# A change to a kernel

A Trainium2 kernel in raw Bass. Each change is traced through the code before it is run; then its result is given, and at the end why.

## The inputs

From the reference program:

~~~python
D_MODEL = 1024
BATCH = 1
SEQ = 256
DEPTH = 1
EPS = 1e-6
POOL_WINDOWS = (2, 4, 8, 16)
N_POOL_GROUPS = len(POOL_WINDOWS)
POOL_WIDTH = D_MODEL // 2
POOL_GC = POOL_WIDTH // N_POOL_GROUPS
HEAD_DIM = 64
N_Q_HEADS = (D_MODEL // 2) // HEAD_DIM
N_KV_HEADS = 2
GROUP = N_Q_HEADS // N_KV_HEADS
ATTN_WIDTH = N_Q_HEADS * HEAD_DIM
KV_WIDTH = N_KV_HEADS * HEAD_DIM
WINDOW = 128
BLOCK = 128
NEG_INF = -1e30
ROPE_THETA = 500000.0
ROT_DIM = HEAD_DIM // 4
N_BRANCHES = 2
GATE_WIDTH = N_BRANCHES * D_MODEL
IN_SPLITS = (POOL_WIDTH, POOL_WIDTH + ATTN_WIDTH, POOL_WIDTH + ATTN_WIDTH + KV_WIDTH,
             POOL_WIDTH + ATTN_WIDTH + 2 * KV_WIDTH)
IN_WIDTH = POOL_WIDTH + ATTN_WIDTH + 2 * KV_WIDTH + GATE_WIDTH
D_FF = 4 * D_MODEL
DEPTH_2 = 2
GRID_W = 64
CTX_LEN = 256
N_MIXERS = 3
FFN_HIDDEN = -(-8 * D_MODEL // (3 * 256)) * 256
CONV_WIDTH = 3
MLA_HEADS = D_MODEL // 64
MLA_Q_LORA = 3 * D_MODEL // 4
MLA_KV_LORA = D_MODEL // 4
MLA_NOPE = 64
MLA_ROPE = 32
def setup_inputs(seed=0):
    out = dict(first_inputs(seed))
    for name, value in second_inputs(seed + 1).items():
        if name != "x":
            out[name + "_2"] = value
    return out
def setup_inputs(seed=0):
    import zlib
    import numpy as np
    out = dict(_drawn_inputs(seed))
    spreads = {}
    factors = {'b_in': 3.151,
     'attn_sinks': 4.764,
     'ctx_2': 24.871,
     'norm_mix_g_2': 6.808,
     'norm_ffn_g_2': 64.0,
     'conv_b_2': 64.0,
     'mla_q_norm_g_2': 64.0,
     'mla_w_q_up_2': 10.459,
     'mla_kv_norm_g_2': 64.0,
     'mla_qn_nope_g_2': 64.0,
     'mla_qn_rope_g_2': 64.0,
     'mla_kn_nope_g_2': 64.0,
     'mla_kn_rope_g_2': 64.0,
     'c_ctx_2': 3.572,
     'mla_w_in_2': 2.849,
     'mla_w_kv_up_2': 2.822,
     'mla_w_out_2': 2.831}
    for name, (base, spread) in spreads.items():
        noise = np.random.default_rng([zlib.crc32(name.encode()), seed]).standard_normal(out[name].shape)
        drawn = base * np.exp(spread * noise) if base else spread * noise
        out[name] = jnp.asarray(drawn.astype(out[name].dtype))
    for name, factor in factors.items():
        out[name] = (out[name] * factor).astype(out[name].dtype)
    return out
~~~

## The kernel

This version passes the check below. Parts that the changes do not touch are left out, as marked.

~~~python
import contextlib
from collections import Counter
import concourse.bass as bass
import numpy as np
from concourse import mybir
P = 128
D = 1024
KT = D // P
SEQ = 256
NT = SEQ // P
CHUNK = 4096
COLS = 512
# ... lines 13 to 15 left out
POOL = 512
HEADS = 8
HD = 64
KVH = 2
IN_W = 3328
Q0, K0, V0, G0 = POOL, POOL + HEADS * HD, POOL + HEADS * HD + KVH * HD, POOL + HEADS * HD + 2 * KVH * HD
# ... lines 22 to 39 left out
def _stream():
# ... lines 41 to 50 left out
    first = [mod("mod_gate0", 0), mod("mod_gate0", 1), mod("mlp", 1), mod("mlp", 3), mod("mlp", 7), mod("mlp", 9)]
# ... lines 52 to 55 left out
    second = [mod("mlp", 13), mod("mlp", 15), mod("mlp", 19), mod("mlp", 21)] + [mod("ffn0", 4 * i + 1) for i in range(4)]
    second += [mod("mod_gate2", 0), mod("mod_gate2", 1), mod("mod_gate3", 0), mod("mod_gate3_half", 0)]
    for i in range(4):
        for j, at in enumerate((0, 2, 3)):
            out += [weight("ffn0", 4 * i + at), second[3 * i + j]]
# ... lines 61 to 97 left out
    def at(self, name, back=0):
        value = self.n[name] - back
        assert value >= 0, name
        if self.turn is not None and self.per.get(name):
            assert value > 0, name
            return self.turn * self.per[name] + value
        return value
    def step(self, name, k=1):
        self.n[name] += k
        return self.at(name)
# ... lines 108 to 117 left out
def build(nc, a, out):
# ... lines 119 to 121 left out
    def at(name, shape, offset, dtype=f32):
        return nc.alloc_sbuf_tensor_at(name, shape, dtype, offset=base + offset)
# ... lines 124 to 150 left out
    PH = -(-(M1 + 6 * K + 64 + 512 + 640 + 256) // ALIGN) * ALIGN
    END = nc.sbuf_usable_end - base
    assert PH + 48 * K <= END, (PH, END)
    proj = at("proj", [P, NT, IN_W], PH)
    w_pool = at("w_pool", [P, 4, P], PH + 26 * K)
    diff = at("diff", [P, 4, SEQ], PH + 28 * K)
# ... lines 157 to 161 left out
    ypool_hi = at("ypool_hi", [P, 4, SEQ], ACT0 + 8 * K, f32r)
    ypool_lo = at("ypool_lo", [P, 4, SEQ], ACT0 + 12 * K, f32r)
    yattn_hi = at("yattn_hi", [P, 4, SEQ], ACT0 + 24 * K, f32r)
    yattn_lo = at("yattn_lo", [P, 4, SEQ], ACT0 + 28 * K, f32r)
    pool_m = at("pool_m", [P, 4, 3, P], ACT0 + 24 * K)
# ... lines 167 to 234 left out
    S = nc.alloc_semaphore
# ... lines 236 to 241 left out
    pool_loaded = S("pool_loaded")
# ... lines 243 to 248 left out
    bias_loaded = S("bias_loaded")
# ... lines 250 to 254 left out
    gemm_done = S("gemm_done")
    gemm_read = S("gemm_read")
# ... lines 257 to 283 left out
    pool_lo = S("pool_lo")
# ... lines 285 to 319 left out
    with nc.Block() as block:
        @block.sync
        def _(sp):
            def slot_free(at):
                if at < 2:
                    return
                if STREAM[at - 2][3]:
                    sp.wait_ge(mod_done, MOD_AT.index(at - 2) + 1)
                else:
                    sp.wait_ge(lo_ready, 2 * (WEIGHT_AT.index(at - 2) + 1))
            def load_mla_in(i, slot):
                first, second = (a["mla_in"][c].rearrange("p (k n) -> p k n", k=KT) for c in range(2))
                dst = raw[:, slot, 0:KT * MLA_W].rearrange("p (k n) -> p k n", k=KT)
                if i == 0:
                    sp.dma_start(dst, first[:, :, 0:MLA_W]).then_inc(loaded[slot], 16)
                elif i == 1:
                    cut = COLS - MLA_W
                    sp.dma_start(dst[:, :, 0:cut], first[:, :, MLA_W:COLS]).then_inc(loaded[slot], 16)
                    sp.dma_start(dst[:, :, cut:MLA_W], second[:, :, 0:MLA_W - cut]).then_inc(rest_loaded[0], 16)
                else:
                    cut = MLA_W - ROPE
                    sp.dma_start(dst[:, :, 0:cut], second[:, :, COLS - cut:COLS]).then_inc(loaded[slot], 16)
                    sp.dma_start(dst[:, :, cut:MLA_W], a["w_pe"]).then_inc(rest_loaded[1], 16)
            for t in range(NT):
                sp.dma_start(x[:, t, :], a["x"][t * P:(t + 1) * P, :]).then_inc(x_loaded[t], 16)
            def spread_bias(c0, c1):
                return a["b_in"][c0:c1].rearrange("(o n) -> o n", o=1).to_broadcast([P, c1 - c0])
            for i, (section, k, width, _) in enumerate(STREAM):
                slot_free(i)
                if section == "mla_in":
                    load_mla_in(k, i % 2)
                elif i == 0:
# ... lines 352 to 362 stand in the diff
            for t in range(NT):
                sp.wait_ge(x_ready, X_UPDATES - NT + 1 + t)
                sp.dma_start(out[t * P:(t + 1) * P, :], x[:, t, :]).then_inc(out_done, 16)
            sp.wait_ge(out_done, 16 * NT)
        @block.gpsimd
        def _(pool):
            def gate_bias(g, slots):
                src = a["mod_gate_b"][2 * g:2 * g + 2, :].rearrange("(o a) n -> o (a n)", o=1).to_broadcast([P, D])
                for k in slots:
                    pool.dma_start(gate[:, k, :], src).then_inc(gate_bias_loaded, 16)
            pool.wait_ge(gemm_done, UNITS_BEFORE_CONV)
            gate_bias(0, (0, 1))
            pool.wait_ge(x_ready, 6)
            gate_bias(1, (0, 1))
            pool.wait_ge(x_ready, 10)
            gate_bias(2, (0,))
            gate_bias(3, (1,))
            n = Count()
            def chained(ins):
                ins.then_inc(pe_chain, 1)
                pool.wait_ge(pe_chain, n.step("chain"))
            every = [P, 2 * NT, ROPE]
            pool.wait_ge(pe_rstd, 1)
            chained(pool.tensor_tensor(pe[:, :, :], pe[:, :, :],
                                       stat[:, RS + 8:RS + 12].rearrange("p (t o) -> p t o", o=1).to_broadcast(every), ALU.mult))
            chained(pool.tensor_tensor(pe[:, :, :], pe[:, :, :],
                                       row("kn_rope", ROPE).rearrange("p (o d) -> p o d", o=1).to_broadcast(every), ALU.mult))
            def parts(ap, k):
                return ap.rearrange("p t (a k d) -> p t a k d", a=2, k=2)[:, :, :, k, :]
            own = pe[:, 0:NT, :]
            turned_parts = pe_t[:, 0:NT, :]
# ... lines 394 to 399 left out
            pool.wait_ge(gemm_done, UNITS_BEFORE_MLA)
# ... lines 401 to 428 left out
        def _(te):
            n = Count()
            def chunk():
                n.step("chunk")
                split_half(1)
                return (n.n["chunk"] - 1) % 2
            def split_half(back):
                te.wait_ge(lo_ready, 2 * n.at("chunk") - back)
            def weights(s, j0, j1):
                return w_hi[:, s, j0:j1], w_lo[:, s, j0:j1]
# ... lines 439 to 443 left out
            def unit():
                n.step("unit")
                if n.n["unit"] > rot["banks"]:
                    te.wait_ge(gemm_read, n.at("unit", rot["banks"]))
                return bank[(n.n["unit"] - 1 - rot["first"]) % rot["banks"]]
            def product(dst, terms, second=None, also=None, before_last=None, pauses=None):
                for j, ((sh, sl), (mh, ml)) in enumerate(terms):
                    for signal, value in (pauses or {}).get(j, ()):
                        te.wait_ge(signal, value)
                    if before_last and j == len(terms) - 1:
                        before_last()
                    if j == second:
                        split_half(0)
                        if also:
                            also()
                    te.matmul(dst, sh, mh, start=(j == 0), stop=False)
                    te.matmul(dst, sh, ml, start=False, stop=False)
                    last = te.matmul(dst, sl, mh, start=False, stop=(j == len(terms) - 1))
                return last
            def product_parts(stationary, second=None):
                b = unit()
                for j, (sh, sl) in enumerate(stationary):
                    if j == second:
                        split_half(0)
                    te.matmul(b[:, :].rearrange("p (a t) -> p a t", a=2), sh, act_parts[:, :, 0, j, :], start=(j == 0), stop=False)
                    last = te.matmul(b[:, 0:SEQ], sl, act_hi[:, 0, j, :], start=False, stop=(j == len(stationary) - 1))
                last.then_inc(gemm_done, 1)
            def act_rows(tt, k):
                t = slice((tt % NT) * P, (tt % NT + 1) * P)
                return act_hi[:, tt // NT, k, t], act_lo[:, tt // NT, k, t]
# ... lines 474 to 498 left out
                    last = te.matmul(mod_ps[q:q + 32, :], cond[:, k, 6 - 2 * j:38 - 2 * j], raw[:, slot, k * COLS:(k + 1) * COLS],
                                     start=(j == 0 and k < 4), stop=(j == of - 1 and k >= 4))
                last.then_inc(mod_done, 1)
            def small_bank():
                n.step("small")
                if n.n["small"] > 1:
                    te.wait_ge(small_read, n.at("small", 1))
            def mod_turn():
                te.wait_ge(mod_row_ready, n.at("batch"))
                turn([mod_row[:, b * P:(b + 1) * P] for b in range(4)])
            def gate_rows(batch, half, q):
                te.wait_ge(sel_ready, 1)
                te.wait_ge(mod_row_ready, batch)
                small_bank()
                te.matmul(small[:, :], sel[:, 2 * half + q, :], mod_row[:, :], start=True, stop=True).then_inc(small_done, 1)
            te.wait_ge(tab_loaded, 16)
            for t in range(NT):
                te.wait_ge(x_loaded[t], 16)
                for half in range(2):
                    turn([x[:, t, (4 * half + j) * P:(4 * half + j + 1) * P] for j in range(4)])
            n.step("chunk")
            for t in range(NT):
                halves = {4 * half: [(norm_ready, n.step("norm"))] for half in range(2)}
                if t == 0:
                    for k, landed in ((0, (first_lo, 1)), (2, (lo_ready, 1)), (4, (first_lo, 2)), (6, (lo_ready, 2))):
                        halves[k] = halves.get(k, []) + [landed]
                b = unit()
                product(b[:, :], [(act_rows(t, k), weights(0, k * COLS, (k + 1) * COLS)) for k in range(KT)], pauses=halves).then_inc(gemm_done, 1)
            for width in (COLS, 256):
                s = chunk()
                for t in range(NT):
# ... lines 530 to 537 stand in the diff
                    d0, c0 = (g % 2) * SEQ, g * P
                    te.matmul(b[:, d0:d0 + P], proj[:, 0, c0:c0 + P], pool_m[:, g, 0, :], start=True, stop=True)
# ... lines 540 to 552 stand in the diff
                    turn([proj[:, t, Q0 + h * HD:Q0 + (h + 1) * HD] for h in range(4 * half, 4 * half + 4)])
            turn([proj[:, t, K0 + j * HD:K0 + (j + 1) * HD] for j in range(KVH) for t in range(NT)])
            rows_chunk()
            def scores(u):
                t, p = u // 4, u % 4
                nk = (t + 1) * P
                b = unit()
                for e in range(2):
                    last = te.matmul(b[:, e * nk:(e + 1) * nk], qT[:, 2 * p + e, t * P:(t + 1) * P], kT[:, p // 2, 0:nk],
                                     start=True, stop=True)
                last.then_inc(gemm_done, 1)
            def turn_probs(u):
                te.wait_ge(probs_ready, u + 1)
                turn([prob[:, u % 4, e, j * P:(j + 1) * P] for e in range(2) for j in range(u // 4 + 1)])
            def values(u, tr):
                t, p = u // 4, u % 4
                if p == 0:
                    small_bank()
                te.wait_ge(tr_read, tr)
                for e in range(2):
                    for j in range(t + 1):
# ... lines 574 to 586 stand in the diff
                scores(u)
            te.wait_ge(bias_rest_loaded, 48)
            for pair in range(2):
                b = unit()
                for g in (2 * pair, 2 * pair + 1):
                    last = te.matmul(b[:, (g % 2) * SEQ:(g % 2 + 1) * SEQ], w_pool[:, g, :], diff[:, g, :], start=True, stop=True)
                last.then_inc(gemm_done, 1)
# ... lines 594 to 604 stand in the diff
                                   weights(s, (4 * cb + k) * COLS, (4 * cb + k + 1) * COLS)) for k in range(4)],
                        second=0 if cb == 1 and t == 0 else None).then_inc(gemm_done, 1)
            def turn_merged(half, t):
                te.wait_ge(merged_ready, 2 * t + half + 1)
                turn([proj[:, t, G0 + (4 * half + j) * P:G0 + (4 * half + j + 1) * P] for j in range(4)])
                return n.n["tr"]
            def mix_unit(s, t, merged, second=None):
# ... lines 612 to 625 stand in the diff
            for cb, t in ((0, 0), (1, 0), (0, 1)):
                branch_unit(s, yattn_hi, yattn_lo, cb, t)
            first_half = turn_merged(0, 0)
            branch_unit(s, yattn_hi, yattn_lo, 1, 1)
            s_mix0 = chunk()
            merged_rows = [(first_half, turn_merged(1, 0))]
            mix_unit(s_mix0, 0, merged_rows[0], 4)
            merged_rows.append((turn_merged(0, 1), turn_merged(1, 1)))
            s_mix1 = chunk()
            mix_unit(s_mix1, 0, merged_rows[0], 4)
            mix_unit(s_mix0, 1, merged_rows[1])
            def turn_x(t):
                for half in range(2):
                    te.wait_ge(x_half_ready, 2 * t + half + 1)
                    turn([x[:, t, (4 * half + j) * P:(4 * half + j + 1) * P] for j in range(4)])
            turn_x(0)
            mix_unit(s_mix1, 1, merged_rows[1])
            def first_up():
                c = n.step("chunk")
                s = (c - 1) % 2
                units = []
                def tokens(t):
                    before = n.n["norm"]
                    n.step("norm", 2)
                    for f in range(4):
                        if t == 0:
                            units.append(unit())
                        for j in range(KT):
                            if f == 0 and j in (0, 4):
                                te.wait_ge(norm_ready, before + 1 + j // 4)
                                te.wait_ge(hi_ready, 2 * c - 1 + j // 4)
# ... lines 657 to 663 left out
                for f in range(4):
# ... lines 665 to 669 left out
                    last.then_inc(gemm_done, 1)
                n.step("hidden", 2)
            def up():
                s = chunk()
                for f in range(4):
                    product_parts([weights(s, j * COLS + f * P, j * COLS + (f + 1) * P) for j in range(KT)], second=4 if f == 0 else None)
                n.step("hidden", 2)
            def down():
                s = chunk()
                for t in range(NT):
                    b = unit()
                    product(b[:, :], [((h1_hi[:, j, t * P:(t + 1) * P], h1_lo[:, j, t * P:(t + 1) * P]),
                                       weights(s, j * COLS, (j + 1) * COLS)) for j in range(8)],
                            second=4 if t == 0 else None, also=hidden_split).then_inc(gemm_done, 1)
# ... lines 684 to 709 left out
            def conv_weights(s, part):
                return [weights(s, k * 384 + part * P, k * 384 + (part + 1) * P) for k in range(KT)]
            def conv_in():
                s = chunk()
                for part in (1, 2, 0):
                    b = unit()
                    product(b[:, :].rearrange("p (s t) -> p s t", s=2), [(w, moving(k)) for k, w in enumerate(conv_weights(s, part))],
                            second=5 if part == 1 else None).then_inc(gemm_done, 1)
# ... lines 718 to 720 left out
            s = chunk()
            for j, part in enumerate((1, 2, 0)):
                b = unit()
                product(b[:, SEQ:2 * SEQ], [(w, (act_hi[:, 1, k, :], act_lo[:, 1, k, :])) for k, w in enumerate(conv_weights(s, part))],
                        second=5 if part == 1 else None)
# ... lines 726 to 728 left out
            for j, part in enumerate((1, 2, 0)):
                product(bank[j][:, 0:SEQ], [(w, (act_hi[:, 0, k, :], act_lo[:, 0, k, :])) for k, w in enumerate(conv_weights(s, part))]
                        ).then_inc(gemm_done, 1)
# ... lines 732 to 747 left out
            def conv_out(s, tt, first):
                b = unit()
                q, t = tt // NT, slice((tt % NT) * P, (tt % NT + 1) * P)
                product(b[:, :], [((conv_hi[:, k, q, t], conv_lo[:, k, q, t]), weights(s, k * COLS, (k + 1) * COLS))
                                  for k in range(KT)], second=4 if tt == 0 else None,
                        before_last=last_feature if first else None).then_inc(gemm_done, 1)
# ... lines 754 to 762 left out
            s = chunk()
            for tt in range(2 * NT):
                conv_out(s, tt, tt == 0)
            s = chunk()
            norm_both(lambda tt: conv_out(s, tt, False), True)
            def gate_up(apart=False):
                s = chunk()
                for f in range(2):
                    for part in range(2):
                        b = unit()
                        cols_of = [weights(s, k * COLS + part * 256 + f * P, k * COLS + part * 256 + (f + 1) * P) for k in range(KT)]
                        half = 4 if f == part == 0 else None
                        if apart:
                            product(b[:, 0:SEQ], [(cols_of[k], (act_hi[:, 0, k, :], act_lo[:, 0, k, :])) for k in range(KT)], second=half)
                            if f == 0:
                                turn_rows(part)
                        else:
                            product(b[:, :].rearrange("p (s t) -> p s t", s=2), [(cols_of[k], moving(k)) for k in range(KT)],
                                    second=half).then_inc(gemm_done, 1)
                if apart:
                    mod_product(1, 2)
                    te.wait_ge(norm_ready, n.step("norm", 4))
                    for f in range(2):
                        for part in range(2):
                            cols_of = [weights(s, k * COLS + part * 256 + f * P, k * COLS + part * 256 + (f + 1) * P) for k in range(KT)]
                            product(bank[2 * f + part][:, SEQ:2 * SEQ], [(cols_of[k], (act_hi[:, 1, k, :], act_lo[:, 1, k, :])) for k in range(KT)]
                                    ).then_inc(gemm_done, 1)
                            gate_rows(4, f, part)
            def down0(s, kts, cb, tt):
                b = unit()
                q, t = tt // NT, slice((tt % NT) * P, (tt % NT + 1) * P)
                product(b[:, :], [((h2_hi[:, k, q, t], h2_lo[:, k, q, t]),
                                   weights(s, (kts * cb + k) * COLS, (kts * cb + k + 1) * COLS)) for k in range(kts)],
                        second=0 if cb == 1 and tt == 0 else None,
                        before_last=last_feature if cb == tt == 0 else None).then_inc(gemm_done, 1)
            def down0_all(kts=4):
                features(kts)
                s = chunk()
# ... lines 801 to 819 left out
            s = chunk()
# ... lines 821 to 824 left out
            def latent(c, s, tt, split_at=None):
                b = unit()
                first = 0 if tt < NT else MLA_W - KVL - ROPE
                product(b[:, first:MLA_W], [(act_rows(tt, k), weights(s, k * MLA_W + first, (k + 1) * MLA_W)) for k in range(KT)],
                        second=split_at).then_inc(gemm_done, 1)
            s_kv = chunk()
# ... lines 831 to 834 left out
            s_q0 = chunk()
# ... lines 836 to 841 left out
            s_q1 = chunk()
# ... lines 843 to 854 left out
            def project(j):
                if j in (0, NT):
                    held["slot"] = chunk()
# ... lines 858 to 865 left out
                if j < NT:
                    t = slice(j * P, (j + 1) * P)
                    last = product(b[:, 0:GH * QK], [((ql_hi[:, k, t], ql_lo[:, k, t]), weights(s, k * GH * QK, (k + 1) * GH * QK))
                                                     for k in range(QKT)], second=3 if j == 0 else None)
                else:
                    t = slice((j - NT) * P, (j - NT + 1) * P)
                    last = product(b[:, :], [((kvl_hi[:, k, t], kvl_lo[:, k, t]), weights(s, k * COLS, (k + 1) * COLS))
                                             for k in range(KVT)], second=1 if j == NT else None)
                last.then_inc(gemm_done, 1)
# ... lines 875 to 877 left out
            def mla_values(g, pair, dst, tr):
                t, p = pair // 2, pair % 2
                te.wait_ge(tr_read, tr)
                for j in range(4):
                    for e in range(2):
                        last = te.matmul(dst[VD * e:VD * (e + 1), p * SEQ + t * P:p * SEQ + (t + 1) * P], v_of[g % 2][:, j, 2 * p + e, :],
                                         prT[:, (2 * pair + e) % 4, j, :], start=(j == 0), stop=(j == 3))
# ... lines 885 to 947 left out
            def o_rows(first=False):
                s = chunk()
                for t in range(NT):
# ... lines 951 to 953 left out
                    product(b[:, :], [((o_hi[:, k, q], o_lo[:, (k + 2) % KT, q]), weights(s, k * COLS, (k + 1) * COLS)) for k in range(KT)],
                            second=4 if t == 0 else None).then_inc(gemm_done, 1)
# ... lines 956 to 960 left out
            def gate_up1():
                s = chunk()
                for f in range(2):
                    for part in range(2):
                        first = part * 256 + f * P
                        product_parts([weights(s, j * COLS + first, j * COLS + first + P) for j in range(KT)], second=4 if f == part == 0 else None)
                n.step("hidden", 2)
            def down1(p, kts, since):
                te.wait_ge(hidden_ready, n.at("hidden", since))
                s = chunk()
                for t in range(NT):
                    for cb in range(2):
                        b = unit()
                        product(b[:, :], [((h3_hi[:, p, k, t * P:(t + 1) * P], h3_lo[:, p, k, t * P:(t + 1) * P]),
                                           weights(s, (kts * cb + k) * COLS, (kts * cb + k + 1) * COLS)) for k in range(kts)],
                                second=0 if cb == 1 and t == 0 else None).then_inc(gemm_done, 1)
# ... lines 977 to 982 left out
            with n.loop(te, 2, chunk=6, unit=24, hidden=8):
# ... lines 984 to 988 left out
            assert n.n["chunk"] == WEIGHTS and n.n["mod"] == len(MOD_AT) and n.n["batch"] == 8
        @block.scalar
        def _(act):
            n = Count()
            def split(width=CHUNK, rest=None, halves=(0, 1)):
# ... lines 994 to 1006 left out
                if n.n["unit"]:
                    act.wait_ge(gemm_done, n.at("unit"))
# ... lines 1009 to 1043 left out
            def mod_copy(mods):
                n.step("batch")
                if n.n["batch"] > 1:
                    act.wait_ge(tr_done, n.at("mod_turned"))
                    if n.n["gate_rows"]:
                        act.wait_ge(small_done, n.at("gate_rows"))
                act.wait_ge(mod_done, n.step("mod", mods))
                act.activation(mod_row[:, :], mod_ps[:, :], ACT.Copy).then_inc(mod_row_ready, 1)
            def mod_turned():
                n.n["mod_turned"] = n.step("tr")
            act.dma_start(tab[:, :], a["tab"][:, 0:NTAB]).then_inc(tab_loaded, 16)
            act.dma_start(cols[:, :], a["cols"]).then_inc(cols_loaded, 16)
            act.dma_start(rows[:, :], a["rows"].rearrange("(o n) -> o n", o=1).to_broadcast([P, NROW])).then_inc(const_loaded, 16)
            act.wait_ge(cond_zero, 2)
            fetch_root_table()
            def first_quarter(j):
                act.wait_ge(first_quarter_loaded[j] if j < 3 else loaded[0], 16)
                first, end = FIRST_QUARTERS[j]
                act.activation(w_hi[:, 0, first:end], raw[:, 0, first:end], ACT.Copy).then_inc(hi_ready if j % 2 else first_hi, 1)
            scaled_hi([act_dst(act_hi, 0, 0, 0)])
            first_quarter(0)
            scaled_hi([act_dst(act_hi, 0, 1, 0)])
            for j in range(1, 4):
                first_quarter(j)
            n.step("split")
            for t in range(NT):
                roots([(x[:, t, :], xn[:, t, :], t)], D)
                n.step("rstd")
            scaled_hi([act_dst(act_hi, 0, half, 1) for half in range(2)])
            act.wait_ge(cols_loaded, 16)
            act.activation(cond[:, :, 6:8], col("cond", 0, 2 * KT).rearrange("p (k s) -> p k s", s=2), ACT.Silu).then_inc(cond_ready, 1)
# ... lines 1075 to 1081 stand in the diff
                    act.wait_ge(gemm_read, n.step("unit"))
                    g = proj[:, t, G0 + k * COLS:G0 + (k + 1) * COLS]
                    act.activation(g, g, ACT.Sigmoid).then_inc(gates_ready, 1)
            def exps(u):
                t, nk = u // 4, (u // 4 + 1) * P
                n.step("unit")
                act.wait_ge(negmax_ready, u + 1)
                if u >= 4:
                    act.wait_ge(tr_done, probs_turned[u - 4])
                for e in range(2):
                    last = act.activation(prob[:, u % 4, e, 0:nk], score[:, u % 2, e, 0:nk], ACT.Exp,
                                          bias=stat[:, NM + 2 * u + e:NM + 2 * u + e + 1],
                                          accum_out=stat[:, LS + 2 * u + e:LS + 2 * u + e + 1])
                last.then_inc(probs_ready, 1)
            probs_turned = {}
            def probs_out(first):
                for u in range(first, first + 4):
                    probs_turned[u] = n.step("tr")
                t = first // 4
# ... lines 1101 to 1106 stand in the diff
            exps(1)
            for pair in range(2):
                act.wait_ge(gemm_read, n.step("unit"))
                act.activation(ypool_hi[:, 2 * pair:2 * pair + 2, :], diff[:, 2 * pair:2 * pair + 2, :], ACT.Copy).then_inc(pool_hi, 1)
            exps(2)
            exps(3)
            gates_sigmoid(2)
            probs_out(0)
            for u in range(4, 8):
                exps(u)
            gates_sigmoid(3)
            probs_out(4)
            fetch_root_table()
            act.wait_ge(gemm_done, n.at("unit"))
            act.dma_start(g_post1[:, :], a["g_mix_post"].rearrange("(o n) -> o n", o=1).to_broadcast([P, D])).then_inc(post1_loaded, 16)
            split()
            n.step("unit", 4)
            for t in range(NT):
                plain_hi(yattn_hi[:, 0:4, t * P:(t + 1) * P])
            split()
            n.step("unit", 4)
            for half in range(2):
                plain_hi(act_dst(act_hi, 0, half, 0))
            split()
            for half in range(2):
                plain_hi(act_dst(act_hi, 0, half, 1))
            def mlp_root(t):
                act.wait_ge(gemm_read, n.at("unit", 1 - t))
                act.wait_ge(ff_eps_ready, 1)
                roots([(mlp[:, t, :], h1[:, 0, :, :].rearrange("p a b -> p (a b)"), t)], D, eps=FF_EPS + t)
# ... lines 1137 to 1142 left out
            def mixed_square(cb, t):
                act.wait_ge(gemm_done, n.step("unit"))
                act.wait_ge(ss_done, n.at("ss"))
                at = SS + t if cb else HALF_SS + t
                act.activation(diff[:, 2 * cb:2 * cb + 2, :].rearrange("p a b -> p (a b)"), bank[(n.n["unit"] - 1) % 4][:, :], ACT.Square,
# ... lines 1148 to 1168 left out
            def first_part(dst):
                act.wait_ge(gemm_done, n.step("unit"))
                act.activation(dst, bank[(n.n["unit"] - 1 - rot["first"]) % 4][:, 0:SEQ], ACT.Copy).then_inc(part_copied, 1)
            rot = {"first": 0}
            def square_hidden(k):
                split()
                for pair in range(2):
                    if n.n["square"] >= 4:
                        act.wait_ge(hidden_ready, n.at("square", 3))
                    for e in range(2):
                        first_part(h1[:, k, pair, e * SEQ:(e + 1) * SEQ])
                    act.wait_ge(h_ready, n.step("square"))
                    act.activation(h1_hi[:, 4 * k + 2 * pair:4 * k + 2 * pair + 2, :], h1[:, k, pair, :].rearrange("p (f t) -> p f t", f=2),
# ... lines 1182 to 1252 left out
            def silu_chunk(first, width=CHUNK, mods=0):
# ... lines 1254 to 1256 left out
                for f in range(2):
                    n.step("unit")
                    act.wait_ge(gemm_done, n.at("unit"))
# ... lines 1260 to 1308 left out
            def take(j, g):
                act.wait_ge(gemm_done, n.step("unit"))
# ... lines 1311 to 1434 left out
        def _(ve):
# ... lines 1436 to 1454 left out
            def unit():
                ve.wait_ge(gemm_done, n.step("unit"))
                return bank[(n.n["unit"] - 1 - rot["first"]) % rot["banks"]]
# ... lines 1458 to 1527 left out
                recips([t])
                ve.wait_ge(rstd_ready, n.at("rstd"))
                chained(ve.scalar_tensor_tensor(src, src, stat[:, RS + t:RS + t + 1], g[:, :], ALU.mult, ALU.mult))
                ve.tensor_tensor(x[:, t, :], x[:, t, :], src, ALU.add).then_inc(x_ready, 1)
                n.step("x")
            ve.memset(cond[:, :, :], 0.0).then_inc(cond_zero, 1)
            ve.memset(stat[:, EPSC:EPSC + 1], EPS).then_inc(cond_zero, 1)
            ve.wait_ge(cols_loaded, 16)
            def first_quarter(j):
                ve.wait_ge(hi_ready if j % 2 else first_hi, j // 2 + 1)
                first, end = FIRST_QUARTERS[j]
                ve.tensor_tensor(w_lo[:, 0, first:end], raw[:, 0, first:end], w_hi[:, 0, first:end].bitcast(f32),
                                 ALU.subtract).then_inc(lo_ready if j % 2 else first_lo, 1)
            scaled_rows(gained("g_mix", 0), before_lower=lambda: first_quarter(0))
            for j in range(1, 4):
                first_quarter(j)
            n.step("split")
            scaled_rows(gained("g_mix", 1))
            recips([0, 1])
            ve.wait_ge(tab_loaded, 16)
            ve.wait_ge(const_loaded, 16)
            ve.tensor_scalar(stat[:, NSINK:NSINK + 8], row("sinks", HEADS), -1.0, None, ALU.mult)
            ve.tensor_tensor(row("kn_nope", NOPE), row("kn_nope", NOPE), row("qn_nope", NOPE), ALU.mult)
            ve.wait_ge(rstd_ready, n.at("rstd"))
            chained(ve.tensor_reduce(sel_vec[:, :], ident.rearrange("p (g r) -> p r g", g=4)[:, 0:4, :], AX.X, ALU.add))
            ve.tensor_copy(sel[:, :, :], sel_vec[:, :].rearrange("p (r o) -> p r o", o=1).to_broadcast([P, 4, P])).then_inc(sel_ready, 1)
            for k, (c0, width) in enumerate(((0, COLS), (Q0, COLS), (K0, 256))):
                split(2048 if k == 1 else CHUNK)
                if k == 0:
                    ve.wait_ge(bias_loaded, 16)
                for t in range(NT):
# ... lines 1559 to 1567 stand in the diff
                c = table("cos1", 8, j=8 * t).rearrange("p (o d) -> p o d", o=1).to_broadcast([P, 10, 8])
                s = table("sin1", 8, j=8 * t).rearrange("p (o d) -> p o d", o=1).to_broadcast([P, 10, 8])
                for j, (src, by) in enumerate(((lo, c), (hi, s), (hi, c), (lo, s))):
                    last = ve.tensor_tensor(rope_t[:, j, t, :, :], src, by, ALU.mult)
                chained(last)
                ve.tensor_tensor(lo, rope_t[:, 0, t, :, :], rope_t[:, 1, t, :, :], ALU.subtract)
                last = ve.tensor_tensor(hi, rope_t[:, 2, t, :, :], rope_t[:, 3, t, :, :], ALU.add)
            last.then_inc(rope_ready, 1)
            ve.wait_ge(bias_rest_loaded, 48)
            def gates_bias(k):
                split()
                for t in range(NT):
                    b = unit()
                    g = slice(G0 + k * COLS, G0 + (k + 1) * COLS)
# ... lines 1582 to 1587 stand in the diff
                    ve.tensor_copy(qT[:, 4 * half:4 * half + 4, t * P:(t + 1) * P],
                                   turned[(n.n["tr"] - 1) % 2][0:HD, :].rearrange("p (h t) -> p h t", h=4)).then_inc(tr_read, 1)
            ve.wait_ge(tr_done, n.step("tr"))
            ve.tensor_copy(kT[:, :, :], turned[(n.n["tr"] - 1) % 2][0:HD, :].rearrange("p (j t) -> p j t", j=KVH)).then_inc(tr_read, 1)
            gates_bias(1)
            def maxima(u):
                t, p = u // 4, u % 4
                nk = (t + 1) * P
                b = unit()
                if u >= 2:
                    ve.wait_ge(probs_ready, u - 1)
                seen = mask[:, (1 - t) * P:(1 - t) * P + nk].rearrange("p (o k) -> p o k", o=1).to_broadcast([P, 2, nk])
                sc = score[:, u % 2, :, 0:nk]
                ve.scalar_tensor_tensor(sc, b[:, 0:2 * nk].rearrange("p (e k) -> p e k", e=2), HD ** -0.5, seen,
                                        ALU.mult, ALU.add).then_inc(gemm_read, 1)
                ve.wait_ge(gemm_read, n.at("unit"))
                chained(ve.tensor_reduce(stat[:, MX:MX + 2], sc, AX.X, ALU.max))
                ve.scalar_tensor_tensor(stat[:, NM + 2 * u:NM + 2 * u + 2], stat[:, MX:MX + 2], -1.0,
                                        stat[:, NSINK + 2 * p:NSINK + 2 * p + 2], ALU.mult, ALU.min).then_inc(negmax_ready, 1)
            def probs_out(first):
                t = first // 4
                ve.wait_ge(negmax_ready, first + 4)
                ve.tensor_tensor(stat[:, ES + 8 * t:ES + 8 * t + 8], row("sinks", HEADS), stat[:, NM + 8 * t:NM + 8 * t + 8],
                                 ALU.add).then_inc(sink_in, 1)
                for u in range(first, first + 4):
                    ve.wait_ge(tr_done, n.step("tr"))
                    if u >= 2:
                        ve.wait_ge(pv_done, u - 1)
                    m = 2 * (t + 1)
                    ve.tensor_copy(pT[:, u % 2, 0:m, :], turned[(n.n["tr"] - 1) % 2][:, 0:m * P].rearrange("p (a b) -> p a b", a=m)
                                   ).then_inc(tr_read, 1)
# ... lines 1619 to 1625 left out
                ve.tensor_tensor(proj[:, t, 0:POOL].rearrange("p (h d) -> p h d", d=HD), small[:, :].rearrange("p (h d) -> p h d", d=HD),
# ... lines 1627 to 1629 left out
            for pair in range(2):
                b = unit()
                g = slice(2 * pair, 2 * pair + 2)
                ve.tensor_tensor(diff[:, g, :], b[:, :].rearrange("p (g t) -> p g t", g=2),
                                 gain_cols("pool_scale", 2 * pair, 2).to_broadcast([P, 2, SEQ]), ALU.mult).then_inc(gemm_read, 1)
            maxima(2)
            maxima(3)
            for pair in range(2):
                g = slice(2 * pair, 2 * pair + 2)
                ve.wait_ge(pool_hi, pair + 1)
                ve.tensor_tensor(ypool_lo[:, g, :], diff[:, g, :], ypool_hi[:, g, :].bitcast(f32), ALU.subtract).then_inc(pool_lo, 1)
# ... lines 1641 to 1646 left out
            def branch_rows(g0, first, cb, t):
                b = unit()
                g = proj[:, t, g0 + cb * COLS:g0 + (cb + 1) * COLS]
                ve.wait_ge(gates_ready, 2 * (first + cb) + t + 1)
                ve.tensor_tensor(g, g, b[:, :], ALU.mult).then_inc(gemm_read, 1)
                if first:
                    ve.wait_ge(gemm_read, n.at("unit"))
                    m = proj[:, t, G0 + cb * COLS:G0 + (cb + 1) * COLS]
# ... lines 1655 to 1660 left out
            for t in range(NT):
                for cb in range(2):
                    branch_rows(G0, 0, cb, t)
            split(halves=(0,))
            branch_rows(G0 + D, 2, 0, 0)
            split(halves=(1,))
            branch_rows(G0 + D, 2, 1, 0)
            merged_low(0, 0)
            branch_rows(G0 + D, 2, 0, 1)
            merged_low(1, 0)
            branch_rows(G0 + D, 2, 1, 1)
# ... lines 1672 to 1675 left out
            def mixed_rows(cb, t):
# ... lines 1677 to 1679 left out
                ve.tensor_tensor(proj[:, t, part], b[:, :], g_post1[:, part], ALU.mult).then_inc(gemm_read, 1)
# ... lines 1681 to 1683 left out
            def mixed_added(t):
# ... lines 1685 to 1687 left out
                for half in range(2):
                    part = slice(half * COLS, (half + 1) * COLS)
                    ve.scalar_tensor_tensor(x[:, t, part], proj[:, t, part], stat[:, RS + t:RS + t + 1], x[:, t, part],
# ... lines 1691 to 1710 left out
            def rectify(i, k):
                split()
                for pair in range(2):
                    if i:
                        ve.wait_ge(hidden_ready, n.at("hidden1", 3))
                    for e in range(2):
                        both_parts(h1[:, k, pair, e * SEQ:(e + 1) * SEQ])
                    ve.wait_ge(gemm_read, n.at("unit"))
                    h = h1[:, k, pair, :]
                    ve.scalar_tensor_tensor(h, h, 0.0, h, ALU.max, ALU.mult).then_inc(h_ready, 1)
                    tiles = slice(4 * k + 2 * pair, 4 * k + 2 * pair + 2)
                    ve.wait_ge(tr_hi, n.step("tr_hi"))
                    ve.tensor_tensor(h1_lo[:, tiles, :], h1[:, k, pair, :].rearrange("p (f t) -> p f t", f=2), h1_hi[:, tiles, :].bitcast(f32),
# ... lines 1724 to 1896 left out
            def take_kv(j):
                b = bank[2 + j % 2]
                ve.wait_ge(gemm_done, n.step("unit"))
# ... lines 1900 to 1948 left out
            def mla_max(u):
                ve.wait_ge(scores_done, n.step("scores"))
# ... lines 1951 to 1970 left out
            def attend_group(g, width=WQ):
                following = g < MH // GH - 1
                every, second = slice(0, SEQ), slice(P, SEQ)
# ... lines 1974 to 2011 left out
                else:
                    o_low(g + 1, g, slice(0, P))
                    o_scaled(g + 2, 4 * g + 4, bank[2], second)
                    o_low(g + 2, g, second)
# ... lines 2016 to 2109 left out
def kernel(**inputs):
# ... lines 2111 to 2141 left out
    stream = {
        "w_in": _blocks(w_in[:, 0:K0]), "w_kv": [_rows_first(w_in[:, K0:G0], KT)],
        "w_gates": _blocks(w_in[:, G0:]), "w_branch": [_down(v["w_branch_pool"][0]), mod_cols[0], _down(v["w_branch_attn"][0]), mod_cols[1]],
# ... lines 2145 to 2166 left out
    arrays["pool_m"] = _pool_matrices()
# ... lines 2168 to 2183 left out
~~~

## The check

Each version is built for the chip and then run in the instruction-level simulator with its race detector on. The run must end, and the outputs must be finite and agree with the reference within bounds. A version can fail by a data race, a semaphore race, a deadlock, NaN or inf, wrong values, a read of memory that it has not written, or a refusal by the build. The simulator fills memory that was never written with NaN and refuses most reads of bytes that still belong to an earlier tile.

## Change 1, to the kernel above

~~~diff
--- before.py
+++ after.py
@@ -352,11 +352,12 @@
                     for j, (first, end) in enumerate(FIRST_QUARTERS):
                         landed = first_quarter_loaded[j] if j < 3 else loaded[0]
                         sp.dma_start(raw[:, 0, first:end], a[section][k][:, first:end]).then_inc(landed, 16)
-                    sp.dma_start(proj[:, 1, 0:G0], spread_bias(0, G0)).then_inc(bias_loaded, 16)
-                    sp.dma_start(pool_m[:, :, :, :], a["pool_m"]).then_inc(pool_loaded, 16)
                 else:
                     sp.dma_start(raw[:, i % 2, 0:width], a[section][k]).then_inc(loaded[i % 2], 16)
                 if i == 1:
+                    sp.dma_start(proj[:, 1, 0:G0], spread_bias(0, G0)).then_inc(bias_loaded, 16)
+                if i == 2:
+                    sp.dma_start(pool_m[:, :, :, :], a["pool_m"]).then_inc(pool_loaded, 16)
                     sp.dma_start(proj[:, 1, G0:IN_W], spread_bias(G0, IN_W)).then_inc(bias_rest_loaded, 16)
                     sp.dma_start(mask[:, :], a["mask"]).then_inc(bias_rest_loaded, 16)
                     sp.dma_start(w_pool[:, :, :], a["w_pool"].rearrange("g c d -> c g d")).then_inc(bias_rest_loaded, 16)
@@ -530,8 +531,16 @@
                     b = unit()
                     product(b[:, 0:width], [(act_rows(t, k), weights(s, k * width, (k + 1) * width)) for k in range(KT)],
                             second=0 if width < COLS else 4 if t == 0 else None).then_inc(gemm_done, 1)
+            def rows_chunk():
+                s = chunk()
+                for t in range(NT):
+                    b = unit()
+                    product(b[:, :], [(act_rows(t, k), weights(s, k * COLS, (k + 1) * COLS)) for k in range(KT)],
+                            second=4 if t == 0 else None).then_inc(gemm_done, 1)
+            proj_read = n.n["unit"]
+            rows_chunk()
             te.wait_ge(pool_loaded, 16)
-            te.wait_ge(gemm_read, n.at("unit"))
+            te.wait_ge(gemm_read, proj_read)
             for pair in range(2):
                 b = unit()
                 for g in (2 * pair, 2 * pair + 1):
@@ -540,13 +549,6 @@
                     te.matmul(b[:, d0 + P:d0 + 2 * P], proj[:, 0, c0:c0 + P], pool_m[:, g, 1, :], start=True, stop=False)
                     last = te.matmul(b[:, d0 + P:d0 + 2 * P], proj[:, 1, c0:c0 + P], pool_m[:, g, 2, :], start=False, stop=True)
                 last.then_inc(gemm_done, 1)
-            def rows_chunk():
-                s = chunk()
-                for t in range(NT):
-                    b = unit()
-                    product(b[:, :], [(act_rows(t, k), weights(s, k * COLS, (k + 1) * COLS)) for k in range(KT)],
-                            second=4 if t == 0 else None).then_inc(gemm_done, 1)
-            rows_chunk()
             te.wait_ge(rope_ready, 1)
             for t in range(NT):
                 for half in range(2):
@@ -574,13 +576,14 @@
                         last = te.matmul(small[:, (2 * p + e) * HD:(2 * p + e + 1) * HD], pT[:, u % 2, e * (t + 1) + j, :],
                                          proj[:, j, V0 + (p // 2) * HD:V0 + (p // 2 + 1) * HD], start=(j == 0), stop=(j == t))
                 last.then_inc(pv_done, 1)
-            def attend(first):
+            def attend(first, between):
                 trs = []
                 for u in range(first, first + 4):
                     turn_probs(u)
                     trs.append(n.n["tr"])
                     if u > first:
                         values(u - 1, trs[-2])
+                between()
                 values(first + 3, trs[-1])
             te.wait_ge(tr_read, n.at("tr"))
             for u in range(2):
@@ -594,11 +597,10 @@
             for u in range(2, 4):
                 scores(u)
             rows_chunk()
-            attend(0)
-            for u in range(4, 8):
+            attend(0, lambda: scores(4))
+            for u in range(5, 8):
                 scores(u)
             rows_chunk()
-            attend(4)
             def branch_unit(s, hi, lo, cb, t):
                 b = unit()
                 product(b[:, :], [((hi[:, k, t * P:(t + 1) * P], lo[:, k, t * P:(t + 1) * P]),
@@ -612,14 +614,19 @@
                 b = unit()
                 product(b[:, :], [(act_rows(t, k), weights(s, k * COLS, (k + 1) * COLS)) for k in range(KT)], second=second,
                         pauses={0: [(tr_read, merged[0])], 4: [(tr_read, merged[1])]}).then_inc(gemm_done, 1)
-            te.wait_ge(pool_lo, 2)
-            s = chunk()
-            branch_unit(s, ypool_hi, ypool_lo, 0, 0)
+            def first_branch():
+                te.wait_ge(pool_lo, 2)
+                split_half(1)
+                branch_unit((n.n["chunk"] - 1) % 2, ypool_hi, ypool_lo, 0, 0)
+            n.step("chunk")
+            attend(4, first_branch)
+            s = (n.n["chunk"] - 1) % 2
+            branch_unit(s, ypool_hi, ypool_lo, 1, 0)
             te.wait_ge(small_read, n.at("small"))
             for t in range(NT):
                 turn([proj[:, t, j * P:(j + 1) * P] for j in range(4)])
             values_turned = n.n["tr"]
-            for cb, t in ((1, 0), (0, 1), (1, 1)):
+            for cb, t in ((0, 1), (1, 1)):
                 branch_unit(s, ypool_hi, ypool_lo, cb, t)
             te.wait_ge(tr_read, values_turned)
             s = chunk()
@@ -1075,7 +1082,6 @@
             for k in range(3):
                 split(2048 if k == 1 else CHUNK)
                 n.step("unit", 2)
-            n.step("unit", 2)
             def gates_sigmoid(k):
                 split()
                 for t in range(NT):
@@ -1101,6 +1107,7 @@
                 act.wait_ge(sink_in, t + 1)
                 act.activation(stat[:, ES + 8 * t:ES + 8 * t + 8], stat[:, ES + 8 * t:ES + 8 * t + 8], ACT.Exp).then_inc(sink_exp, 1)
             gates_sigmoid(0)
+            n.step("unit", 2)
             n.step("tr", 5)
             gates_sigmoid(1)
             exps(0)
@@ -1559,9 +1566,6 @@
                     b = unit()
                     ve.scalar_tensor_tensor(proj[:, t, c0:c0 + width], b[:, 0:width], stat[:, RS + t:RS + t + 1],
                                             proj[:, 1, c0:c0 + width], ALU.mult, ALU.add).then_inc(gemm_read, 1)
-            for pair in range(2):
-                b = unit()
-                ve.tensor_copy(diff[:, 2 * pair:2 * pair + 2, :].rearrange("p g t -> p (g t)"), b[:, :]).then_inc(gemm_read, 1)
             for t in range(NT):
                 heads = proj[:, t, Q0:V0].rearrange("p (h d) -> p h d", d=HD)
                 lo, hi = heads[:, :, 0:8], heads[:, :, 8:16]
@@ -1582,6 +1586,9 @@
                     ve.scalar_tensor_tensor(proj[:, t, g], b[:, :], stat[:, RS + t:RS + t + 1], proj[:, 1, g], ALU.mult,
                                             ALU.add).then_inc(gemm_read, 1)
             gates_bias(0)
+            for pair in range(2):
+                b = unit()
+                ve.tensor_copy(diff[:, 2 * pair:2 * pair + 2, :].rearrange("p g t -> p (g t)"), b[:, :]).then_inc(gemm_read, 1)
             for t in range(NT):
                 for half in range(2):
                     ve.wait_ge(tr_done, n.step("tr"))
~~~

### Trace

1. Hunks in order.
- sync: `proj[:, 1, 0:G0]` (`bias_loaded`) moves from i == 0 to i == 1. `pool_m` (`pool_loaded`) and the three `bias_rest_loaded` loads, which followed at i == 1, now run at i == 2.
- tensor 530/540: `rows_chunk` is defined earlier, and its first call (gates 0) now precedes the two pooling units. `proj_read` freezes the unit count.
- tensor 574/594: `attend` takes `between`. `scores(4)` runs before `values(3)`, and `attend(4)` moves down.
- tensor 612: the first pool branch unit runs before `values(7)`, and unit (1, 0) runs before the turns of `proj[:, t, 0:POOL]`.
- scalar 1075/1101: `n.step("unit", 2)` moves after `gates_sigmoid(0)`.
- vector 1559/1582: the two `diff` copies move after `gates_bias(0)`.

2. Does the later load order starve anything? At i == 2, `slot_free(2)` waits `lo_ready` >= 2. The first quarters with odd j give those two increments from the vector engine, and they need only weights 0, `x` and the constants. The vector engine's loop k = 0 then splits chunk 1 (loaded at i == 1, no wait) and waits `bias_loaded` 16, also issued at i == 1. No bias is needed before `lo_ready` 2. `pool_loaded` and `bias_rest_loaded` are needed only after that. No cycle exists here.

3. Can the later DMAs overwrite something? `pool_m` shares ACT0 + 24K with `yattn_hi`. That buffer is written by `plain_hi(yattn_hi[...])`, long after pooling. The columns `proj[:, 1, G0:IN_W]` are first touched by `gates_bias(0)`, behind `ve.wait_ge(bias_rest_loaded, 48)`. `w_pool` is read behind the tensor engine's own wait for 48, and `mask` first in `maxima(0)`, after that vector wait. All closed.

4. Unit numbers on the three engines. Tensor: input chunks are units 1-6, gates 0 are 7, 8, pooling 9, 10, gates 1 are 11, 12, scores(0), (1) are 13, 14, pool product 15, 16, scores(2), (3) are 17, 18, gates 2 are 19, 20. Scalar: three splits step 2 each, giving 6; `gates_sigmoid(0)` takes 7, 8; the moved step gives 10; `gates_sigmoid(1)` takes 11, 12; exps 13, 14; pool 15, 16. Vector: 6, then `gates_bias(0)` 7, 8, `diff` 9, 10, `gates_bias(1)` 11, 12. The three agree.

5. Is a weight slot rewritten too early, now that the scalar engine's count is smaller at `gates_sigmoid(0)`? Its split is chunk 4, slot 0; the last readers of that slot are chunk 2's units 5, 6. The wait `act.wait_ge(gemm_done, n.at("unit"))` is for 6, which covers them. Next, chunk 5 in slot 1 waits for 10, and its last readers are gates 0, units 7, 8. Covered. Gates 0 on the tensor engine is the fourth chunk and needs `lo_ready` 7, then 8: chunk 3, split in loop k = 2 on both engines. That split waits for unit 4, so it does not depend on the moved code.

6. Pooling inputs and banks. `te.wait_ge(gemm_read, proj_read)` is for 6. The columns 0:512 of `proj` come from units 1, 2, so they are complete; waiting for 8 would be unnecessary. PSUM has eight banks; the scalar code indexes `% 4`, with two `turned`, `small` and `mod_ps` beside them, which fits four rotating banks. Unit 9 in bank 0 waits for read 5 and unit 10 in bank 1 for read 6, and both are behind the wait for 6. Units 7, 8 use banks 2, 3 after reads 3, 4. No bank is shared with a live read.

7. Does anything read `diff` before its later write? The reader is the `w_pool` product, units 15 and 16. `unit()` at 15 waits `gemm_read` 11 with four banks, and the copies are reads 9 and 10. The increment sits on each copy, so it marks its completion. The scaling by `pool_scale`, which overwrites `diff`, waits `gemm_done` for 15, after the product has read. This closes with one count to spare.

8. Is there a cycle around turns and rope? The vector engine issues `rope_ready`, then units 7, 8, then 9, 10, then the q copies. The tensor engine issues 7, 8, 9, 10, then waits `rope_ready`, then turns. Each consumer follows the same order. Gates 1 need chunk 4's `lo_ready`, produced at the head of `gates_bias(0)`, with the scalar half needing only `gemm_done` 6. No cycle.

9. `attend(0, lambda: scores(4))`. Scores(4) is unit 21, waiting `gemm_read` 17, which is `maxima(2)`. That runs on the vector engine before gates 2. It does not need `values(3)`. Its bank 0 is apart from `small`, where `values` accumulates, so a `first_mm` there cannot clear the bits of `small`; the Trainium skill page on PSUM confines the clearing to the written bank. `maxima(4)` writes `score[:, 0]` after `probs_ready` 3. Units 22-24 follow as before, and gates 3 stay 25, 26.

10. `attend(4, first_branch)`. `n.step("chunk")` makes the count 8; `split_half(1)` waits `lo_ready` 15, the slot is 1. Could this deadlock, because `values(7)` now comes after the wait? It would if the vector engine split chunk 7 only after `probs_out(4)`, since the attention output drained there needs `values(7)`. The vector lines 1641 to 1646 that fix the order are left out. The scalar order is printed: `exps(4..7)`, `gates_sigmoid(3)`, `probs_out(4)`. `gates_sigmoid(3)` waits for reads 25, 26, which only `gates_bias(3)` can give, and `sink_exp` for the second group comes afterward. A vector `probs_out(4)` ahead of `gates_bias(3)` would then hold back the sink exponentials that its output needs, a stall in the original too. So the split very probably precedes it. The scalar split needs `gemm_done` 24, already issued.

11. The rest of that block. `pool_lo` 2 precedes in vector order. Unit 27 waits for read 23 (`maxima(6)`), unit 28 for 24; both come before `attend(4)` is drained. Unit 28 has `second=0` and waits `lo_ready` 16, chunk 7's second half. Units 29, 30 wait for 25, 26. The order (0,0), (1,0), (0,1), (1,1) in (cb, t) equals the vector engine's `for t ... for cb`. Does an earlier unit 27 let a `gemm_done` waiter through before `values(7)`? The scalar waits after `probs_out(4)` are for 26, unchanged in meaning, and then 30, which is behind `values(7)`. The vector engine reads 27 only after its own `probs_out(4)`.

12. `te.wait_ge(small_read, n.at("small"))` still precedes the turns of the attention output, and `values_turned` is still taken after them. `turn` is not called inside either `between`, so `trs[-1]` names the same turn for `values`.

13. No fault is found. The riskiest access is the pool branch ahead of `values(7)`, whose `lo_ready` 15 rests on `gates_bias(3)` standing before the vector `probs_out(4)`; the scalar order `gates_sigmoid(3)` then `probs_out(4)` supports that. The moved `diff` write is closed by unit 15's wait for 11. The forecast is a pass, with a deadlock the remaining risk.

Verdict before the run: it passes the check (chance of passing: 87 in 100).

### Result

The version failed with a data race.

~~~text
RaceCondition: Single-core race (core 0)
READ(proj_68) without proper synchronization with prior op WRITE(proj_68) which is DVE instruction #27, but this READ is only synchronized with DVE instructions through #26.
Prior Instruction I-8881 : DVE TensorScalarPtr wait:S[gemm_done]>=3 out=[dt.float32@proj_68_set+512:[[6656, 128], [1, 512]]] in=[dt.float32@bank2_set:[[512, 128], [1, 512]], dt.float32@stat_66_set+32:[[160, 128], [1, 1]], dt.float32@proj_68_set+3840:[[6656, 128], [1, 512]]] op0=AluOpType.mult reverse0=False op1=AluOpType.add reverse1=False apply_transpose=False is_tensor_scalar_addr=False is_scalar_tensor_tensor=True is_tensor_tensor_scan=False negate_second_output=False  update:S[gemm_read]++1
Current Instruction I-8892 : DVE TensorTensor out=[dt.float32@rope_t_83_set:[[640, 128], [1, 80]]] in=[dt.float32@proj_68_set+512:[[6656, 128], [64, 10], [1, 8]], dt.float32@tab_59_set+128:[[288, 128], [0, 10], [1, 8]]] op=AluOpType.mult 
~~~

## Trying a fix

The message names two DVE instructions. I-8881, DVE instruction #27, waits `gemm_done` >= 3 and writes `proj` from element 512: unit 3, the q columns of row tile 0. I-8892 is the first rope product. It reads those columns while ordered only through #26. In the original, the `diff` copies stood between: their wait for pooling's `gemm_done` 7 followed the tensor engine's wait for `gemm_read` 6, so unit 7 carried the completion of all six writes back to DVE. Removing those copies from before the rope loop set off the race; `gemm_done` 6 says nothing of DVE's own writes. A repair must order writes 3 to 6 before the rope reads of q and k in both tiles. One wait for `gemm_read` 6 before the loop does this and leaves pooling after gates 0.

~~~diff
--- before.py
+++ after.py
@@ -1567,4 +1567,5 @@
                     ve.scalar_tensor_tensor(proj[:, t, c0:c0 + width], b[:, 0:width], stat[:, RS + t:RS + t + 1],
                                             proj[:, 1, c0:c0 + width], ALU.mult, ALU.add).then_inc(gemm_read, 1)
+            ve.wait_ge(gemm_read, n.at("unit"))
             for t in range(NT):
                 heads = proj[:, t, Q0:V0].rearrange("p (h d) -> p h d", d=HD)
~~~

The vector count is 6 before rope, and all six increments come from vector instructions already issued, so the wait orders every q and k write first and cannot close a cycle. No other count changes. The `diff` readers stay behind reads 9 and 10, and `gates_bias(0)` uses DMA-loaded bias columns. What remains is another lost ordering that this race hid, or the left-out vector order around the two `attend` calls; a pass is likely. Chance of passing: 86 in 100.

The patched version passed the check.

The run confirms that the added wait for `gemm_read` 6 removes the reported race and that no other ordering fault shows in the check; the patched version was not run on a chip. The text before the patch is too strong where it says that `gemm_done` 6 says nothing of DVE's own writes: through `gemm_read` 2 and the weight split before unit 3 it covers writes 1 and 2, but none of writes 3 to 6. The patch cures the fault. It is slightly coarse: the rotary reads of row tile 0 need writes up to 5 but also wait for 6. Every move of the change stays, and no hunk was tested alone.

## Why change 1 failed

The rule is that program order on DVE does not order a write before a read. The Trainium skill's VectorE page agrees that a same-engine read-after-write needs a semaphore. Before the change, the pooling units and their vector waits protected these lines. Harm on a chip is unclear: that page measured stale reads with adjacent operations and none with one intervening, and here unit 6's write at least stands between unit 5's write and the first read.

The trace in hindsight. Step 8 is right that there is no cycle, but it is where the fault was missed. It asked only about a cycle and rested on "Each consumer follows the same order." It never listed which waits left with the removed `diff` block, nor asked what completed the `proj` writes before the rotary reads.

With the block moved, the last wait before the read is `gemm_done` 6, and unit 6 on the tensor engine needs only `gemm_read` 2 and the weight split before unit 3. Step 6 noted the tensor engine's wait for 6 but used it only for the pooling inputs and banks, not for the vector engine's own later reads.

Step 7 followed the moved copies to their reader and did not look at the place they left. Step 13 therefore found no fault and named the wrong access as the riskiest: it was the rotary read of `proj`, not the pool branch ahead of `values(7)`. The unit, bank and chunk counts hold on a recount. The deadlock weighed in step 10 did not appear in the patched version, which keeps that order.

To carry over. When a block with waits is moved or removed from between an engine's write and a later read of the same bytes, by the same engine or another, trace which completions its waits proved, including through another engine, and check that a remaining wait still covers the write.
